# A change to a kernel

A Trainium2 kernel in Tile for eight cores. Each change is traced through the code before it is run; then its result is given, and at the end why.

## The inputs

From the reference program:

~~~python
D_MODEL = 2048
BATCH = 1
SEQ = 256
DEPTH = 2
GRID_W = 64
CTX_LEN = 256
GLA_HEADS = 4
GLA_DK = 256
GLA_DV = 256
GLA_KEY_W = GLA_HEADS * GLA_DK
GLA_VAL_W = GLA_HEADS * GLA_DV
GLA_GATE_RANK = 16
GLA_TAU = 16.0
GLA_CHUNK = 64
CONV_W = D_MODEL // 2
CONV_K = 3
POOL_W = D_MODEL
POOL_WINDOWS = (2, 4, 8, 16)
POOL_GROUP = POOL_W // len(POOL_WINDOWS)
E_SIZES = (GLA_KEY_W, GLA_VAL_W, GLA_GATE_RANK, GLA_GATE_RANK, GLA_KEY_W, GLA_VAL_W,
           CONV_W, CONV_W, CONV_W, CONV_W)
E_IN = sum(E_SIZES)
E_STATE_COLS = GLA_KEY_W + GLA_VAL_W + 2 * GLA_GATE_RANK
E_MIX = GLA_VAL_W + CONV_W
O_IN = 2 * POOL_W
LN_EPS = 1e-5
kernel_name = 'hybrid_gla_shortconv_pool_deepnorm_prefix'
_drawn_inputs = setup_float32
def setup_float32(seed: int = 0) -> dict:
    key = jax.random.key(0)
    ks = jax.random.split(key, 20)
    ne = (DEPTH + 1) // 2
    no = DEPTH // 2
    beta = (8.0 * DEPTH) ** -0.25
    def nrm(k, shape, s):
        return jax.random.normal(k, shape, jnp.float32) * s
    return {
        'x': nrm(ks[0], (BATCH, SEQ, D_MODEL), 1.0),
        'c': nrm(ks[1], (BATCH, D_MODEL), 1.0),
        'ctx': nrm(ks[2], (BATCH, CTX_LEN, D_MODEL), 1.0),
        'c_ctx': nrm(ks[3], (D_MODEL,), 1.0),
        'w_ada': nrm(ks[4], (DEPTH, D_MODEL, 3 * D_MODEL), 0.5 * D_MODEL ** -0.5),
        'b_ada': nrm(ks[5], (DEPTH, 3 * D_MODEL), 0.02),
        'ln_g': 1.0 + nrm(ks[6], (DEPTH, D_MODEL), 0.02),
        'ln_b': nrm(ks[7], (DEPTH, D_MODEL), 0.02),
        'w_in_e': nrm(ks[8], (ne, D_MODEL, E_IN), D_MODEL ** -0.5),
        'w_gate_f': nrm(ks[9], (ne, GLA_GATE_RANK, GLA_KEY_W), GLA_GATE_RANK ** -0.5),
        'b_gate_f': nrm(ks[10], (ne, GLA_KEY_W), 0.1),
        'w_gate_b': nrm(ks[11], (ne, GLA_GATE_RANK, GLA_KEY_W), GLA_GATE_RANK ** -0.5),
        'b_gate_b': nrm(ks[12], (ne, GLA_KEY_W), 0.1),
        'gla_norm_w': 1.0 + nrm(ks[13], (ne, GLA_DV), 0.02),
        'conv_w': nrm(ks[14], (ne, CONV_K, CONV_W), CONV_K ** -0.5),
        'w_out_e': nrm(ks[15], (ne, E_MIX, D_MODEL), beta * E_MIX ** -0.5),
        'w_in_o': nrm(ks[16], (no, D_MODEL, O_IN), D_MODEL ** -0.5),
        'w_pool': nrm(ks[17], (no, len(POOL_WINDOWS), POOL_GROUP, POOL_GROUP), POOL_GROUP ** -0.5),
        'pool_scale': 1.0 + nrm(ks[18], (no, POOL_W), 0.02),
        'w_out_o': nrm(ks[19], (no, POOL_W, D_MODEL), beta * POOL_W ** -0.5),
    }
def setup_float32(seed=0):
    import zlib
    import numpy as np
    out = dict(_drawn_inputs(seed))
    spreads = {}
    factors = {'ctx': 6.51,
     'c_ctx': 8.0,
     'b_ada': 6.833,
     'w_gate_f': 8.0,
     'b_gate_f': 8.0,
     'w_gate_b': 8.0,
     'b_gate_b': 8.0,
     'gla_norm_w': 48.163,
     'pool_scale': 49.293}
    for name, (base, spread) in spreads.items():
        noise = np.random.default_rng([zlib.crc32(name.encode()), seed]).standard_normal(out[name].shape)
        drawn = base * np.exp(spread * noise) if base else spread * noise
        out[name] = jnp.asarray(drawn.astype(out[name].dtype))
    for name, factor in factors.items():
        out[name] = (out[name] * factor).astype(out[name].dtype)
    return out
def setup_inputs():
    return {k: jnp.asarray(v).astype(jnp.bfloat16) for k, v in setup_float32(0).items()}
~~~

## The kernel

This version passes the check below. Parts that the changes do not touch are left out, as marked.

~~~python
import numpy as np
import ml_dtypes
from concourse import mybir
import concourse.bass as bass
from concourse.libnrt import PhysicalAddress, get_dma_mask_from_physical, logical_to_physical_core_id
BF = mybir.dt.bfloat16
F32 = mybir.dt.float32
ACT = mybir.ActivationFunctionType
ALU = mybir.AluOpType
AX = mybir.AxisListType
D = 2048
L = 256
KT = 16
EPS = 1e-5
ALPHA = 4.0 ** 0.25
SMALL = (1, 2, 4, 8, 16)
BIG = (32, 64, 128)
WINDOWS = (2, 4, 8, 16)
def input_shard_spec():
    every = ("core_a", "core_b", "hbm")
    return {
        "x": (None, None, every),
# ... lines 23 to 47 left out
def pool_table():
    tab = np.zeros((4, 128, 12), np.float32)
    for n, w in enumerate(WINDOWS):
        for r in range(4):
            lo = min(max(r - w // 2, 0), 4)
            hi = min(max(r + w - w // 2, 0), 4)
            for a in range(2):
                for half in range(2):
                    q = 2 * a + half
                    tab[n, 64 * half:64 * half + 64, 4 * a + r] = float(lo <= q < hi) - (hi - lo) * float(q == r)
            tab[n, :, 8 + r] = 1.0 / (hi - lo)
    return tab
def phys_of(arm, rank):
    base = arm.logical - arm.logical % 8
    return logical_to_physical_core_id(base + rank, arm.node_id_4)
def send_args(arm, rank):
    phys = phys_of(arm, rank)
    pa = PhysicalAddress.from_phys(phys, node_id=arm.node_id_4)
    return dict(pid=pa.pnc, routing_id=pa.rid, dma_engine_mask=get_dma_mask_from_physical(arm.pa.phys, phys))
def arrivals(arm, rank):
    return bin(get_dma_mask_from_physical(phys_of(arm, rank), arm.pa.phys)).count("1")
def kernel(tc, ins, outs):
    nc = tc.nc
# ... lines 71 to 75 left out
    PE, DVE, POOL, SP, SC = (mybir.EngineType.PE, mybir.EngineType.DVE, mybir.EngineType.Pool, mybir.EngineType.SP,
                             mybir.EngineType.Activation)
    sp = nc.sync.partition_id()
    with tc.sbuf_pool(name="sbuf", bufs=1) as pool, tc.psum_pool(name="psum", bufs=1) as ps, tc.manual_schedule():
        def sb(shape, dt, name, **kw):
            return pool.tile(shape, dt, name=name, **kw)
        def bank(name, i):
            return ps.tile([128, 512], F32, name=name, tag=f"bank{i}")
        def bankb(name, i):
            return ps.tile([128, 1024], BF, name=name, tag=f"bank{i}")
        mm = nc.tensor.matmul
        def warm(n):
            if n:
                w = bank("warm", 7)
                for _ in range(n):
                    mm(w[:], lhsT=wrm[:, 0:128], rhs=wrm[:], start=True, stop=True)
# ... lines 92 to 96 left out
        AB = sb([128, 2, 4, 256], BF, "AB")
        QG = sb([128, 2, 256], BF, "QG")
        CD = sb([128, 2, 2, 256], BF, "CD")
# ... lines 100 to 108 left out
        gat = [sb([128, 8, 256], BF, f"gat{t}") for t in range(2)]
        wie = ins["w_in_e"][0]
        wA = sb([128, KT, 288], BF, "wA", tag="wA")
        shared = [t[:] for t in (*uTx, uTc, AB, QG, CD, ya_all, yb_all, o_recv, mod1, *t_all, st1_all, z_recv, *z_all, st2_all, *gat)]
        UX, UX1, UC, SAX, SAC, SB, SCD, SYA, SO, SYB, SM1, ST0, ST1, SST1, SZ, SZ0, SZ1, SSA, SSB, SGA, SGB = range(21)
        with tc.collective(replica_groups=group, shared_outs=shared, sems=21) as cc:
            S = cc.sems
            incs = {}
            def bcast(i, dst, src, pat):
                incs[i] = (cc.remote_dma_broadcast_einops(dst, src, remote_sem=S[i], repeat=pat), dst)
            def arrive(i):
                cc.wait_inc(S[i], incs[i][0], acquire=[incs[i][1]])
            def swap(sends, waits):
                for arm in tc.SwitchCoreId([POOL], n=128):
                    r = arm.logical % 8
                    for i, dst, src in sends:
                        cc.remote_dma(dst(r % 2), src(r % 2), remote_sem=S[i], **send_args(arm, r ^ 1))
                    for i, dst, *n in waits:
                        cc.wait_inc(S[i], arrivals(arm, r ^ 1) * (n[0] if n else 1), acquire=[dst(r % 2)])
            DEP = mybir.DependencyInfo(mybir.DependencyClass.Sync, mybir.DependencyReason.DATA)
            big = []
            def ld(out, in_, after=None, eng=None):
                i = (eng or nc.sync).dma_start(out=out, in_=in_)
                if after is not None:
                    for a in (after if isinstance(after, (list, tuple)) else [after]):
                        tc.add_manual_dep(i.ins, a.ins.name, DEP, reason="pace")
                return i
            def ldw(out, in_, after=None):
                deps = [big[-2]] if len(big) >= 2 else []
                if after is not None:
                    deps += after if isinstance(after, list) else [after]
                big.append(ld(out, in_, after=deps))
            rows_c = sb([32, 128], BF, "rows_c")
            rows_b = sb([12, 128], BF, "rows_b")
            rows_v = sb([64, 128], BF, "rows_v")
            ident = sb([128, 128], BF, "ident")
            xo = sb([128, 2, 256], BF, "xo")
            co = sb([128, 2, 256], BF, "co")
            wada0 = sb([128, 2, KT, 256], BF, "wada0", tag="w16a")
            wB = sb([128, KT, 256], BF, "wB", tag="w8b")
            def halves(dst, src, after=None):
                v = src.rearrange("(k p) n -> p k n", p=128)
                for hh in range(2):
                    ldw(dst[:, 8 * hh:8 * hh + 8, :], v[:, 8 * hh:8 * hh + 8, :], after=after)
                    after = None
            pre = sb([128, 1], F32, "pre")
            mhalf = sb([128, 4], F32, "mhalf")
            nc.vector.memset(mhalf[:], -0.5)
            for i, (nm, n) in enumerate((("ln_g", 16), ("ln_b", 16))):
                ld(rows_v[16 * i:16 * i + 16, :], ins[nm][0].rearrange("(k p) -> k p", p=128), eng=nc.gpsimd)
            ld(rows_v[32:33, :], ins["b_gate_f"][0:1, :], eng=nc.gpsimd)
            ld(rows_v[33:34, :], ins["b_gate_b"][0:1, :], eng=nc.gpsimd)
            ld(rows_v[34:35, :], ins["gla_norm_w"][0:1, :], eng=nc.gpsimd)
            ld(rows_v[35:38, :], ins["conv_w"][0, :, :], eng=nc.gpsimd)
            ld(rows_v[38:40, :], ins["pool_scale"][0, :].rearrange("(k p) -> k p", p=128), eng=nc.gpsimd)
            wg_bf = sb([64, 2, 128], BF, "wg_bf")
            nc.gpsimd.memset(wg_bf[:], 0.0)
            for q in range(2):
                ld(wg_bf[32 * q:32 * q + 16, 0, :], ins["w_gate_f"][0, :, :], eng=nc.gpsimd)
                ld(wg_bf[32 * q + 16:32 * q + 32, 1, :], ins["w_gate_b"][0, :, :], eng=nc.gpsimd)
            wv0 = [ins["w_ada"][0, :, bass.ds(a * D + sp * 256, 256)].rearrange("(k p) n -> p k n", p=128) for a in range(2)]
            def ld_ada(a, hh):
                big.append(ld(wada0[:, a, 8 * hh:8 * hh + 8, :], wv0[a][:, 8 * hh:8 * hh + 8, :]))
            ld(wA[:, :, 256:288], wie[:, 2048:2080].rearrange("(k p) n -> p k n", p=128), eng=nc.scalar)
            ld(xo[:], ins["x"][0].rearrange("(a p) d -> p a d", p=128), eng=nc.scalar)
            ld_ada(0, 0)
            ld(rows_c[0:16, :], ins["c"][0].rearrange("(k p) -> k p", p=128), eng=nc.scalar)
            ld(rows_c[16:32, :], ins["c_ctx"][:].rearrange("(k p) -> k p", p=128), eng=nc.scalar)
            ld(ident[:], ident_d[:], eng=nc.scalar)
            nc.scalar.activation(pre[:], mhalf[:, 0:1], ACT.Silu)
            ld_ada(0, 1)
            acp_id = nc.scalar.partition_id()
            acp = acp_id % 2
            for l in range(2):
                ld(rows_b[6 * l:6 * l + 6, :], ins["b_ada"][l].rearrange("(a n) -> a n", a=3)[:, bass.ds(acp_id * 256, 256)].rearrange("a (k p) -> a k p", p=128), eng=nc.scalar)
            ld_ada(1, 0)
            ld_ada(1, 1)
            lnr = sb([4, 256], BF, "lnr")
            for i, nm in enumerate(("ln_g", "ln_b")):
                ld(lnr[2 * i:2 * i + 2, :], ins[nm][:, bass.ds(acp_id * 256, 256)], eng=nc.scalar)
            tab = sb([128, 12], F32, "tab")
            ld(tab[:], tab_d[bass.ds(acp_id // 2, 1), :, :].rearrange("o p c -> p (o c)"), eng=nc.scalar)
            par = sp % 2
            hd = sp // 2
            wAv = wie[:, bass.ds(par * 1024 + hd * 256, 256)].rearrange("(k p) n -> p k n", p=128)
            big.append(ld(wA[:, 0:8, 0:256], wAv[:, 0:8, :]))
            big.append(ld(wA[:, 8:12, 0:256], wAv[:, 8:12, :]))
            wrm = sb([128, 512], BF, "wrm")
            nc.vector.memset(wrm[:], 0.0)
            ones_bf = sb([128, 128], BF, "ones_bf")
            nc.vector.memset(ones_bf[:], 1.0)
            ones_f = sb([128, 256], F32, "ones_f")
            nc.vector.memset(ones_f[:], 1.0)
            for g in gat:
                nc.vector.memset(g[:], 0.0)
# ... lines 204 to 210 left out
            def own_T(v, raw):
                for j in range(2):
                    for a_ in range(2):
                        nc.tensor.transpose(xTv[v][:, j, 128 * a_:128 * a_ + 128], raw[:, a_, 128 * j:128 * j + 128], ident[:])
# ... lines 215 to 220 left out
            ax = sb([128, 2, 256], F32, "ax")
            for a, hh in ((0, 0), (0, 1), (1, 0), (1, 1)):
                for j in range(2):
                    for k in range(8 * hh, 8 * hh + 8):
                        mm(mp[:, 4 * a + 2 * j:4 * a + 2 * j + 2], lhsT=wada0[:, a, k, 128 * j:128 * j + 128], rhs=sil[:, k, :], start=a == 0 and j == 0 and k == 0, stop=k == KT - 1, skip_group_check=True)
                if (a, hh) == (0, 0):
                    nc.tensor.transpose(tp[:, 32:44], rows_b[:, :], ident[0:12, 0:12])
                    nc.vector.tensor_copy(out=cb[:], in_=tp[:, 32:44])
                    ts_(out=cb[:, 2:4], in0=cb[:, 2:4], scalar1=1.0, scalar2=None, op0=ALU.add)
                    ts_(out=cb[:, 8:10], in0=cb[:, 8:10], scalar1=1.0, scalar2=None, op0=ALU.add)
            nc.tensor.transpose(tp[:, 64:104], rows_v[0:40, :], ident[0:40, 0:40])
            lnp = [bank("lnp", 6), bank("lnp", 5)]
            for i, q in enumerate((0, 2, 1, 3)):
                mm(lnp[i // 2][:, 256 * (i % 2):256 * (i % 2) + 256], lhsT=ident[0:4, q:q + 1].to_broadcast([4, 128]), rhs=lnr[:], start=True, stop=True)
            warm(5)
            ms = sb([128, 4, 2], F32, "ms")
            mev = tt_(out=ms[:], in0=mp[:, 0:8].rearrange("p (t v) -> p t v", v=2), in1=cb[:, 0:4].unsqueeze(2).to_broadcast([128, 4, 2]), op=ALU.add)
            uo = [sb([128, 2, 256], BF, f"uo{v}") for v in range(2)]
            for j in range(2):
                xev = ts_(out=uo[0][:, j, :], in0=xTv[0][:, j, :], scalar1=ms[:, 2 + j, 0:1], scalar2=ms[:, j, 0:1], op0=ALU.mult, op1=ALU.add)
                bcast((UX, UX1)[j], uTx[j][:], uo[0][:, j, :], "R p f -> S p R f")
            nc.scalar.activation(pre[:], mhalf[:, 0:1], ACT.Softplus)
# ... lines 243 to 253 left out
            fold = sb([128, 64], F32, "fold")
            tt_(out=fold[:], in0=ident[:, 0:64], in1=ident[:, 64:128], op=ALU.add)
            mgt = sb([128, 2, 256], BF, "mgt")
            tt_(out=mgt[:].rearrange("p a (r c) -> p (a r) c", c=64), in0=fold[:].unsqueeze(1).to_broadcast([128, 8, 64]),
# ... lines 258 to 260 left out
            arrive(UX1)
            wBv = wie[:, bass.ds(2080 + par * 1024 + hd * 256, 256)].rearrange("(k p) n -> p k n", p=128)
            big.append(ld(wA[:, 12:16, 0:256], wAv[:, 12:16, :], after=xev))
            ld(co[:], ins["ctx"][0].rearrange("(a p) d -> p a d", p=128), after=xev)
            for hh in range(2):
                big.append(ld(wB[:, 8 * hh:8 * hh + 8, :], wBv[:, 8 * hh:8 * hh + 8, :], after=xev))
            wCD = sb([128, 2, KT, 256], BF, "wCD", tag="w16a")
            nla = [sb([128, 2, 256], F32, f"nla{v}") for v in range(2)]
            rT = [sb([64, 256], BF, f"rT{v}") for v in range(2)]
            gx = sb([128, 514], F32, "gx")
# ... lines 271 to 275 left out
            pend = []
            def fill(n):
                for _ in range(min(n, len(pend))):
                    f = pend.pop(0)
                    f()
            def ux(v, k):
                return uTx[k % 2][:, k // 2, :] if v == 0 else uTc[:, k // 2, k % 2, :]
            KORD = (list(range(0, 12, 2)), list(range(1, 12, 2)), list(range(12, KT)))
            def proj_a(v):
                aps = [bank("ap", 4), bank("ap", 5)]
                for ks in KORD:
                    for t in range(2):
                        for k in ks:
                            pend.append(lambda t=t, k=k: mm(aps[t][:, 0:288], lhsT=ux(v, k)[:, 128 * t:128 * t + 128], rhs=wA[:, k, :], start=k == 0, stop=k == KT - 1, skip_group_check=True))
                return aps
            def evac_r(v, aps):
                for t in range(2):
                    nc.vector.tensor_copy(out=rtk[v][:, t, 0:32], in_=aps[t][:, 256:288])
                    tt_(out=rtk[v][:, t, 32:64], in0=aps[t][:, 256:288], in1=rtk[v][:, t, 0:32], op=ALU.subtract)
            def evac_ab(v, aps):
                for t in range(2):
                    i = nc.scalar.copy(AB[:, bass.ds(acp, 1), 2 * v + t, :], aps[t][:, 0:256].unsqueeze(1))
                return i
            def gate_r(v):
                rp = bankb("rp", 1)
                for t in range(2):
                    nc.tensor.transpose(rp[0:64, 128 * t:128 * t + 128], rtk[v][:, t, :], ident[:])
                nc.scalar.copy(rT[v][:], rp[0:64, 0:256])
            def gate_zmm(v):
                zp = bank("zp", (2, 1)[v])
                for d in range(2):
                    mm(zp[:, 256 * d:256 * d + 256], lhsT=wg_bf[:, d, :], rhs=rT[v][:], start=True, stop=True)
                return zp
            def gate_act_z(v, zp):
                for d in range(2):
                    i = nc.scalar.activation(nla[v][:, d, :], zp[:, 256 * d:256 * d + 256], ACT.Softplus, scale=-1.0, bias=nbg[:, d:d + 1])
                return i
            def gate_scan(v):
                t = (gx, gc)[v]
                for d in range(2):
                    nc.vector.tensor_tensor_scan(out=t[:, 257 * d + 1:257 * d + 257], data0=ones_f[:], data1=nla[v][:, d, :], initial=0.0, op0=ALU.mult, op1=ALU.add)
            gop = gx[:, 1:513]
            gref = gx[:].rearrange("p (d w) -> p d w", w=257)
            dfs = {}
            def level_diff(s, eng=None):
                sub = (eng or nc.vector).tensor_tensor
                nb = 128 // s
                df = sb([128, 2, 256], F32, f"df{s}", tag="df", bufs=8)
                opv = gop.rearrange("p (d b h s) -> p d b h s", d=2, b=nb, h=2)
                dfv = df[:].rearrange("p d (b h s) -> p d b h s", b=nb, h=2)
                ref = gref[:, :, s:257:2 * s].unsqueeze(3).to_broadcast([128, 2, nb, s])
                sub(out=dfv[:, :, :, 0, :], in0=ref, in1=opv[:, :, :, 0, :], op=ALU.subtract)
                sub(out=dfv[:, :, :, 1, :], in0=opv[:, :, :, 1, :], in1=ref, op=ALU.subtract)
                dfs[s] = df
            des = {}
            kdec = sb([128, 2, 256], BF, "kdec")
            qdec = sb([128, 2, 256], BF, "qdec")
            tots = sb([128, 2], F32, "tots")
            def level_exp(s):
                des[s] = sb([128, 2, 256], BF, f"de{s}", tag="de", bufs=8)
                nc.scalar.activation(des[s][:], dfs[s][:], ACT.Exp, scale=-1.0 / 16)
            def projT(w, name, i):
                o = bank(name, i)
                for hh in range(2):
                    for m in range(2):
                        for k in range(8 * hh, 8 * hh + 8):
                            pend.append(lambda m=m, k=k: mm(o[:, 256 * m:256 * m + 256], lhsT=w[:, k, 128 * m:128 * m + 128], rhs=ux(0, k), start=k == 0 and m == 0, stop=k == KT - 1, skip_group_check=True))
                return o
            kqk = sb([128, 3, 256], BF, "kqk")
            kcx = sb([128, 256], BF, "kcx")
            W = {}
            def level_mul(s, eng=None):
                mul = (eng or nc.vector).tensor_tensor
                nb = 128 // s
                w = sb([128, 2, 256], BF, f"wl{s}", tag="wl", bufs=8)
                wvw = w[:].rearrange("p d (b h s) -> p d b h s", b=nb, h=2)
                dev = des[s][:].rearrange("p d (b h s) -> p d b h s", b=nb, h=2)
                kv = kqk[:].rearrange("p d (b h s) -> p d b h s", b=nb, h=2)
                for h in range(2):
                    mul(out=wvw[:, :, :, h, :], in0=dev[:, :, :, h, :], in1=kv[:, h:h + 2, :, h, :], op=ALU.mult)
                W[s] = w
            cmb = sb([128, 11, 64], BF, "cmb")
            lev_ps = {}
            def score_mm(s):
                w = W[s]
                if s == 128:
                    mm(ab[:, 0, 128:256], lhsT=w[:, 0, 0:128], rhs=w[:, 0, 128:256], start=True, stop=True)
                    mm(ab[:, 1, 0:128], lhsT=w[:, 1, 128:256], rhs=w[:, 1, 0:128], start=True, stop=True)
                elif s == 64:
                    for t in range(2):
                        o = 128 * t
                        mm(ab[0:64, t, o + 64:o + 128], lhsT=w[:, 0, o:o + 64], rhs=w[:, 0, o + 64:o + 128], start=True, stop=True)
                        mm(ab[64:128, t, o:o + 64], lhsT=w[:, 1, o + 64:o + 128], rhs=w[:, 1, o:o + 64], start=True, stop=True)
                elif s == 32:
                    for t in range(2):
                        for h in range(2):
                            o, p0 = 128 * t + 64 * h, 64 * h
                            mm(ab[p0:p0 + 64, t, o:o + 64], lhsT=w[:, 0, o:o + 64], rhs=w[:, 0, o:o + 64], start=True, stop=True)
                    for t in range(2):
                        for h in range(2):
                            o, p0 = 128 * t + 64 * h, 64 * h
                            mm(ab[p0 + 32:p0 + 64, t, o:o + 32], lhsT=w[:, 1, o + 32:o + 64], rhs=w[:, 1, o:o + 32], start=True, stop=True)
                else:
                    n = SMALL[::-1].index(s)
                    c = bank("cps", 2 + n % 2)[:, 0:192].rearrange("p (a c) -> p a c", a=3)
                    lev_ps[s] = c
                    for t in range(2):
                        for b in range(4):
                            o = 128 * t + 32 * b
                            for d in range(2):
                                mm(c[32 * b:32 * b + 32, d, 32 * t:32 * t + 32], lhsT=w[:, d, o:o + 32], rhs=w[:, d, o:o + 32], start=True, stop=True)
                            if s == 16:
                                mm(c[32 * b:32 * b + 32, 2, 32 * t:32 * t + 32], lhsT=kqk[:, 0, o:o + 32], rhs=kqk[:, 1, o:o + 32], start=True, stop=True)
            def score_mask(s):
                n = SMALL[::-1].index(s)
                lo, hi = (0, 3) if n == 0 else (2 * n + 1, 2 * n + 3)
                tt_(out=cmb[:, lo:hi, :].rearrange("p a (t c) -> p a t c", t=2), in0=lev_ps[s][:, 0:hi - lo, :].rearrange("p a (t c) -> p a t c", t=2), in1=masks[:, lo:hi, :].unsqueeze(2).to_broadcast([128, hi - lo, 2, 32]), op=ALU.mult)
            def score_sum(s):
                n = SMALL[::-1].index(s)
                lo, hi = (0, 3) if n == 0 else (2 * n + 1, 2 * n + 3)
                for i in range(lo, hi):
                    mm(red[:, 0:64], lhsT=ident[:], rhs=cmb[:, i, :], start=i == 0, stop=i == 10, skip_group_check=True)
            a0 = proj_a(0)
            fill(24)
            own_T(1, co)
            for j in range(2):
                if j == 0:
                    nc.scalar.activation(uo[1][:, j, :], xTv[1][:, j, :], ACT.Identity, scale=ms[:, 2 + j, 1:2], bias=ms[:, j, 1:2])
                else:
                    ts_(out=uo[1][:, j, :], in0=xTv[1][:, j, :], scalar1=ms[:, 2 + j, 1:2], scalar2=ms[:, j, 1:2], op0=ALU.mult, op1=ALU.add)
            bcast(UC, uTc[:], uo[1][:], "R p j f -> S p R j f")
            fill(32)
            evac_r(0, a0)
            bp = projT(wB, "bp", 6)
            fill(6)
            gate_r(0)
            abev = evac_ab(0, a0)
            swap([(SAX, lambda p: AB[:, p, 0:2, :], lambda p: AB[:, p, 0:2, :])], [])
            arrive(UC)
            wCv = wie[:, bass.ds(5152 - par * 1024 + hd * 256, 256)].rearrange("(k p) n -> p k n", p=128)
            fill(3)
            z0 = gate_zmm(0)
            zev = gate_act_z(0, z0)
            ldw(wCD[:, 0, 0:8, :], wCv[:, 0:8, :], after=[abev, zev])
            gate_scan(0)
            nc.scalar.activation(pre[:], mhalf[:, 0:1], ACT.Exp)
            level_diff(128, nc.gpsimd)
            level_diff(32)
            fill(64)
            bsend = sb([128, 256], BF, "bsend")
            nc.vector.tensor_copy(out=bsend[:], in_=bp[:, bass.ds((1 - dvp) * 256, 256)])
            level_diff(16)
            bev = nc.scalar.copy(QG[:, bass.ds(acp, 1), :], bp[:, bass.ds(acp * 256, 256)].unsqueeze(1))
            ldw(wCD[:, 0, 8:16, :], wCv[:, 8:16, :], after=bev)
            masks = sb([128, 11, 32], BF, "masks")
            ld(masks[:], mask_d[:])
            halves(wCD[:, 1], wie[:, bass.ds(6176 + par * 1024 + hd * 256, 256)])
            swap([(SB, lambda p: QG[:, p, :], lambda p: bsend[:])], [(SAX, lambda p: AB[:, 1 - p, 0:2, :])])
            woe = sb([128, KT, 256], BF, "woe")
            halves(woe, ins["w_out_e"][0])
            wpl = sb([128, 4, 256], BF, "wpl")
            for h in range(2):
                half = par if h == 0 else (1 - par)
                ld(wpl[:, 2 * h:2 * h + 2, :],
                   ins["w_pool"][0, bass.ds(hd, 1), bass.ds(half * 256, 256), bass.ds(par * 256, 256)].rearrange("o (k p) n -> p (o k) n", p=128))
            wgt0 = sb([128, KT, 256], BF, "wgt0", tag="w8")
            halves(wgt0, ins["w_ada"][0, :, bass.ds(2 * D + sp * 256, 256)])
            level_exp(32)
            level_exp(16)
            a1 = proj_a(1)
            fill(2)
            kp = bankb("kp", 3)
            for t in range(2):
                nc.tensor.transpose(kp[:, 128 * t:128 * t + 128], AB[:, 0, t, bass.ds(pep * 128, 128)], ident[:])
            fill(15)
            nc.vector.tensor_copy(out=kqk[:, 0, :], in_=kp[:, 0:256])
            nc.vector.tensor_copy(out=kqk[:, 2, :], in_=kp[:, 0:256])
            level_diff(8)
            level_exp(8)
            swap([], [(SB, lambda p: QG[:, 1 - p, :])])
# ... lines 456 to 465 left out
            score_mm(32)
            fill(5)
            score_mm(16)
            level_mul(8)
            level_diff(2)
            level_exp(2)
            fill(5)
            level_diff(1)
            score_mm(8)
            fill(64)
            evac_r(1, a1)
            cp_bank = projT(wCD[:, 0], "cp", 6)
            fill(3)
            level_exp(1)
            level_exp(128)
# ... lines 481 to 484 left out
            score_mask(16)
            fill(3)
            z1 = gate_zmm(1)
            dp_bank = projT(wCD[:, 1], "dp", 4)
            score_sum(16)
            gate_act_z(1, z1)
            nc.scalar.activation(pre[:], mhalf[:, 0:1], ACT.Exp)
            level_mul(128, nc.gpsimd)
            swap([(SAC, lambda p: AB[:, p, 2:4, :], lambda p: AB[:, p, 2:4, :])], [])
            wada1s = sb([128, 2, KT, 256], BF, "wada1s")
            level_mul(4)
            score_mask(8)
            score_mm(4)
            fill(3)
            score_sum(8)
            level_mul(2)
            score_mask(4)
            score_mm(2)
            fill(3)
            score_sum(4)
            level_mul(1)
            score_mask(2)
            score_mm(1)
            fill(3)
            score_sum(2)
            level_mul(64, nc.gpsimd)
            swap([], [(SAC, lambda p: AB[:, 1 - p, 2:4, :])])
            wav = [ins["w_ada"][1, :, bass.ds(a * D + sp * 256, 256)].rearrange("(k p) n -> p k n", p=128) for a in range(2)]
            for a, hh in ((1, 0),):
                ldw(wada1s[:, a, 8 * hh:8 * hh + 8, :], wav[a][:, 8 * hh:8 * hh + 8, :])
            score_mask(1)
            score_mm(128)
            fill(3)
            score_sum(1)
            score_mm(64)
            gate_scan(1)
            ts_(out=tots[:, 0:1], in0=gc[:, 256:257], scalar1=-1.0 / 16, scalar2=None, op0=ALU.mult)
            nc.scalar.activation(kdec[:, 1, :], gc[:, 257:513], ACT.Exp, scale=-1.0 / 16)
            nc.scalar.activation(kdec[:, 0, :], gc[:, 1:257], ACT.Exp, scale=1.0 / 16, bias=tots[:, 0:1])
            fill(8)
            kc = bankb("kc", 5)
            for t in range(2):
                nc.tensor.transpose(kc[:, 128 * t:128 * t + 128], AB[:, 0, 2 + t, bass.ds(pep * 128, 128)], ident[:])
            fill(4)
            st = [sb([128, 256], BF, f"st{i}") for i in range(2)]
            def abq(off):
                f = abf[:]
                return f[:, 0:512].rearrange("p (t w) -> p t w", t=4)[:, off:4 - off:3 - 2 * off, :]
            nc.scalar.copy(st[0][:].rearrange("p (t i) -> p t i", t=2), abq(0))
            nc.scalar.copy(st[1][:].rearrange("p (t i) -> p t i", t=2), abq(1))
            nc.scalar.activation(qdec[:, 0, :], gx[:, 1:257], ACT.Exp, scale=-1.0 / 16)
            nc.scalar.activation(qdec[:, 1, :], gx[:, 257:513], ACT.Exp, scale=1.0 / 16, bias=tots[:, 1:2])
            nc.gpsimd.tensor_tensor(out=qdec[:], in0=qdec[:], in1=kqk[:, 1:2, :].to_broadcast([128, 2, 256]), op=ALU.mult)
            tt_(out=kdec[:], in0=kdec[:], in1=kc[:, 0:256].unsqueeze(1).to_broadcast([128, 2, 256]), op=ALU.mult)
            ktp = bankb("ktp", 1)
            for d in range(2):
                for a in range(2):
                    nc.tensor.transpose(ktp[:, 128 * (2 * d + a):128 * (2 * d + a) + 128], kdec[:, d, 128 * a:128 * a + 128], ident[:])
            kdT = sb([128, 4, 128], BF, "kdT")
            nc.vector.tensor_copy(out=kdT[:], in_=ktp[:, 0:512].rearrange("p (t c) -> p t c", t=4))
            std = st[0][:].rearrange("p (t w) -> p t w", t=2)
            for b in range(4):
                nc.vector.tensor_copy(out=std[32 * b:32 * b + 32, :, 32 * b:32 * b + 32], in_=red[32 * b:32 * b + 32, 0:64].rearrange("p (t c) -> p t c", t=2))
            fill(4)
            s0p = bank("s0p", 5)
            s0 = sb([128, 2, 256], BF, "s0")
            for d in range(2):
                for a in range(2):
                    mm(s0p[:, 256 * d:256 * d + 256], lhsT=kdT[:, 2 * d + a, :], rhs=AB[:, 1, 2 + a, :], start=a == 0, stop=a == 1)
            nc.scalar.copy(s0[:], s0p[:].rearrange("p (d n) -> p d n", d=2))
            op = [bank("op", 1), bank("op", 3)]
            for t in range(2):
                mm(op[t][:, 0:256], lhsT=st[1][:, 128 * (1 - t):128 * (1 - t) + 128], rhs=AB[:, 1, 1 - t, :], start=True, stop=False)
                mm(op[t][:, 0:256], lhsT=st[0][:, 128 * t:128 * t + 128], rhs=AB[:, 1, t, :], start=False, stop=False)
            fill(2)
            for t in range(2):
                for d in range(2):
                    mm(op[t][:, 0:256], lhsT=qdec[:, d, 128 * t:128 * t + 128], rhs=s0[:, d, :], start=False, stop=d == 1)
            os_ = [sb([128, 256], BF, f"os{t}", tag="ws", bufs=4) for t in range(2)]
            nc.scalar.copy(os_[0][:], op[0][:, 0:256])
            oev = nc.vector.tensor_copy(out=os_[1][:], in_=op[1][:, 0:256])
            swap([(SO, lambda p, t=t: o_recv[:, 256 * t:256 * t + 256], lambda p, t=t: os_[t][:]) for t in range(2)], [(SO, lambda p: o_recv[:], 2)])
            wio = [sb([128, KT, 256], BF, "wio0", tag="w8b"), sb([128, KT, 288], BF, "wio1", tag="wA")]
            wiov = [ins["w_in_o"][0, :, bass.ds(a * D + sp * 256, 256)].rearrange("(k p) n -> p k n", p=128) for a in range(2)]
            def ld_wio(a, hh, after=None):
                ldw(wio[a][:, 8 * hh:8 * hh + 8, 0:256], wiov[a][:, 8 * hh:8 * hh + 8, :], after=after)
            ldw(wada1s[:, 1, 8:16, :], wav[1][:, 8:16, :], after=oev)
            ldw(wada1s[:, 0, 0:8, :], wav[0][:, 0:8, :])
            fill(64)
            cds = sb([128, 2, 256], BF, "cds", tag="wl", bufs=8)
            def evac_cd(i, b_):
                if i == 0:
                    nc.scalar.copy(cds[:, i, :], b_[:, bass.ds((1 - acp) * 256, 256)])
                else:
                    nc.vector.tensor_copy(out=cds[:, i, :], in_=b_[:, bass.ds((1 - dvp) * 256, 256)])
                return nc.scalar.copy(CD[:, bass.ds(acp, 1), i, :], b_[:, bass.ds(acp * 256, 256)].unsqueeze(1))
            evac_cd(0, cp_bank)
            gbs = sb([128, 256], F32, "gbs", tag="de", bufs=8)
            nc.scalar.activation(gbs[:], QG[:, 1, :], ACT.Silu)
            gw = sb([128, 256], F32, "gw", tag="de", bufs=8)
            nc.scalar.mul(gw[:], gbs[:], cols[:, 34:35])
            ssq = sb([128, 2], F32, "ssq")
            o_sum = [sb([128, 256], F32, f"o_sum{t}", tag="de", bufs=8) for t in range(2)]
            o_sq = sb([128, 256], F32, "o_sq", tag="de", bufs=8)
            for t in range(2):
                tt_(out=o_sum[t][:], in0=op[t][:, 0:256], in1=o_recv[:, 256 * t:256 * t + 256], op=ALU.add)
                nc.scalar.activation(o_sq[:], o_sum[t][:], ACT.Square, accum_out=ssq[:, t:t + 1])
            cdev = evac_cd(1, dp_bank)
            ldw(wada1s[:, 0, 8:16, :], wav[0][:, 8:16, :], after=cdev)
            sv = sb([128, 2], F32, "sv")
            ts_(out=sv[:], in0=ssq[:], scalar1=1.0 / 256, scalar2=EPS, op0=ALU.mult, op1=ALU.add)
            rr = sb([128, 2], F32, "rr")
            nc.gpsimd.tensor_tensor(out=rr[:], in0=sv[:], in1=mhalf[:, 0:2], op=ALU.pow)
            swap([(SCD, lambda p: CD[:, p], lambda p: cds[:])], [])
            on = sb([128, 2, 128], BF, "on")
            otp = bankb("otp", 2)
            gp = bank("gp", 5)
            def gate0(j):
                for k in range(KT):
                    mm(gp[:, j:j + 1], lhsT=wgt0[:, k, 128 * j:128 * j + 128], rhs=sil[:, k, 0:1], start=j == 0 and k == 0, stop=k == KT - 1, skip_group_check=True)
            def mod_mm(a, j):
                for k in range(KT):
                    mm(gp[:, 2 + 2 * a + j:3 + 2 * a + j], lhsT=wada1s[:, a, k, 128 * j:128 * j + 128], rhs=sil[:, k, 0:1], start=False, stop=k == KT - 1, skip_group_check=True)
            warm(3)
            gate0(0)
            gate0(1)
            for t in range(2):
                ts_(out=on[:, t, :], in0=o_sum[t][:, bass.ds(dvp * 128, 128)], scalar1=rr[:, t:t + 1], scalar2=None, op0=ALU.mult)
                nc.tensor.transpose(otp[:, 128 * t:128 * t + 128], on[:, t, :], ident[:])
            swap([], [(SCD, lambda p: CD[:, 1 - p])])
            uc = sb([128, 4, 64], F32, "uc", tag="de", bufs=8)
            cv = sb([128, 4, 64], F32, "cv", tag="de", bufs=8)
            nc.gpsimd.tensor_tensor(out=uc[:].rearrange("p r c -> p (r c)"), in0=CD[:, 0, 0, :], in1=CD[:, 0, 1, :], op=ALU.mult)
            stt(out=cv[:].rearrange("p r c -> p (r c)"), in0=CD[:, 0, 0, :], scalar=cols[:, 36:37], in1=CD[:, 0, 1, :], op0=ALU.mult, op1=ALU.mult)
            yb = sb([128, 256], BF, "yb")
            yev = tt_(out=yb[:], in0=otp[:, 0:256], in1=gw[:], op=ALU.mult)
            bcast(SYB, yb_all[:], yb[:], "R p f -> S p R f")
            mod_mm(1, 0)
            mod_mm(1, 1)
            mod_mm(0, 0)
            mod_mm(0, 1)
            warm(6)
            gas = sb([128, 256], F32, "gas", tag="de", bufs=8)
            nc.scalar.activation(gas[:], CD[:, 1, 1, :], ACT.Silu)
            gab = sb([128, 256], F32, "gab", tag="de", bufs=8)
            nc.gpsimd.tensor_tensor(out=gab[:], in0=gas[:], in1=CD[:, 1, 0, :], op=ALU.mult)
            stt(out=cv[:, :, 1:64], in0=uc[:, :, 0:63], scalar=cols[:, 35:36], in1=cv[:, :, 1:64], op0=ALU.mult, op1=ALU.add)
            stt(out=cv[:, :, 0:63], in0=uc[:, :, 1:64], scalar=cols[:, 37:38], in1=cv[:, :, 0:63], op0=ALU.mult, op1=ALU.add)
            ya = sb([128, 256], BF, "ya")
            yaev = tt_(out=ya[:], in0=gab[:], in1=cv[:].rearrange("p r c -> p (r c)"), op=ALU.mult)
            bcast(SYA, ya_all[:], ya[:], "R p f -> S p R f")
            gt0 = sb([128, 2], F32, "gt0")
            tt_(out=gt0[:], in0=gp[:, 0:2], in1=cb[:, 4:6], op=ALU.add)
            m1s = sb([128, 4], F32, "m1s")
            tt_(out=m1s[:], in0=gp[:, 2:6], in1=cb[:, 6:10], op=ALU.add)
            bcast(SM1, mod1[:], m1s[:], "R p a -> S p R a")
            ld_wio(0, 0, yaev)
            ld_wio(0, 1)
            arrive(SYB)
            o0 = [bank("o0", 0), bank("o0", 4)]
            for j in range(2):
                for r in range(8):
                    mm(o0[j][:, 0:256], lhsT=woe[:, r, 128 * j:128 * j + 128], rhs=yb_all[:, r, :], start=r == 0, stop=False)
            arrive(SYA)
            gmo = sb([128, 2], F32, "gmo")
            tt_(out=gmo[:], in0=m1s[:, 2:4], in1=cols[:, bass.ds(dv * 2, 2)], op=ALU.mult)
            gg = sb([128, 2], F32, "gg")
            tt_(out=gg[:], in0=gt0[:], in1=gmo[:], op=ALU.mult)
            axg = sb([128, 2, 256], F32, "axg", tag="df", bufs=8)
            for j in range(2):
                nc.scalar.mul(axg[:, j, :], ax[:, j, :], gmo[:, j:j + 1])
            tm = [sb([128, 256], BF, f"tm{j}") for j in range(2)]
            tf = [sb([128, 256], F32, f"tf{j}", tag="df", bufs=8) for j in range(2)]
            tsq = [sb([128, 256], BF, f"tsq{j}") for j in range(2)]
            tb = [sb([128, 256], BF, f"tb{j}") for j in range(2)]
            for j in range(2):
                for r in range(8):
                    mm(o0[j][:, 0:256], lhsT=woe[:, 8 + r, 128 * j:128 * j + 128], rhs=ya_all[:, r, :], start=False, stop=r == 7)
                tmev = stt(out=tm[j][:], in0=o0[j][:, 0:256], scalar=gg[:, j:j + 1], in1=axg[:, j, :], op0=ALU.mult, op1=ALU.add)
                bcast(ST0 + j, t_all[j][:], tm[j][:], "R p f -> S p R f")
            arrive(SM1)
# ... lines 666 to 669 left out
            tt_(out=gm[:, :, :, 1], in0=mod1[:, :, 2:4], in1=lnbc, op=ALU.mult)
            tt_(out=gm[:, :, :, 1], in0=gm[:, :, :, 1], in1=mod1[:, :, 0:2], op=ALU.add)
            gmb = sb([128, KT, 2], BF, "gmb")
            nc.vector.tensor_copy(out=gmb[:], in_=gm[:].rearrange("p r j c -> p (r j) c"))
            for j in range(2):
                stt(out=tf[j][:], in0=o0[j][:, 0:256], scalar=gt0[:, j:j + 1], in1=ax[:, j, :], op0=ALU.mult, op1=ALU.add)
                nc.scalar.activation(tsq[j][:], tf[j][:], ACT.Square)
                if j == 0:
                    nc.scalar.copy(tb[j][:], tf[j][:])
                else:
                    nc.vector.tensor_copy(out=tb[j][:], in_=tf[j][:])
            cst = [sb([128, 2, 2], BF, f"cst{a}") for a in range(2)]
            csc = [sb([2, 256], BF, f"csc{a}") for a in range(2)]
            def colsum(a):
                csp = bank("csp", (2, 7)[a])
                for m in range(2):
                    for k in range(KT):
                        mm(csp[:, 2 * m:2 * m + 2], lhsT=wio[a][:, k, 128 * m:128 * m + 128], rhs=gmb[:, k, :], start=k == 0, stop=k == KT - 1)
                nc.vector.tensor_copy(out=cst[a][:], in_=csp[:, 0:4].rearrange("p (m c) -> p m c", c=2))
            def colsum_t(a):
                ctp = bankb("ctp", (5, 1)[a])
                for m in range(2):
                    nc.tensor.transpose(ctp[0:2, 128 * m:128 * m + 128], cst[a][:, m, :], ident[:])
                nc.vector.tensor_copy(out=csc[a][:], in_=ctp[0:2, 0:256])
# ... lines 694 to 711 left out
            wada1g = sb([128, 2, KT, 256], BF, "wada1g", tag="w16a")[:, 0]
            halves(wada1g, ins["w_ada"][1, :, bass.ds(2 * D + sp * 256, 256)])
            arrive(ST0)
            arrive(ST1)
            arrive(SST1)
            xp = [bank("xp", 1), bank("xp", 3)]
            def xp_mm(j, t):
                for r in range(8):
                    mm(xp[t][:, 0:256], lhsT=t_all[j][:, r, 128 * t:128 * t + 128], rhs=wio[0][:, 2 * r + j, :], start=j == 0 and r == 0, stop=False, skip_group_check=True)
            xp_mm(0, 0)
            xp_mm(0, 1)
            def moments(src, name, k):
                tot = sb([128, 4], F32, name + "tot")
                nc.vector.tensor_reduce(out=tot[:], in_=src[:].rearrange("p r f -> p f r"), axis=AX.X, op=ALU.add)
                m2 = sb([128, 2], F32, name + "m2")
                stt(out=m2[:], in0=tot[:, 0:2], scalar=-k / (float(D) * D), in1=tot[:, 0:2], op0=ALU.mult, op1=ALU.mult)
                nmu = sb([128, 2], F32, name + "nmu")
                ts_(out=nmu[:], in0=tot[:, 0:2], scalar1=-1.0 / D, scalar2=None, op0=ALU.mult)
                ve = sb([128, 2], F32, name + "ve")
                stt(out=ve[:], in0=tot[:, 2:4], scalar=k / D, in1=m2[:], op0=ALU.mult, op1=ALU.add)
                ts_(out=ve[:], in0=ve[:], scalar1=0.0, scalar2=EPS * k, op0=ALU.max, op1=ALU.add)
                rstd = sb([128, 2], F32, name + "rstd")
# ... lines 734 to 744 left out
            def gfill(n):
                for _ in range(min(n, len(gpend))):
                    m, j, r = gpend.pop(0)
                    mm(gtp[m][:, 0:256], lhsT=wio[1][:, 2 * r + j, 128 * m:128 * m + 128], rhs=t_all[j][:, r, :], start=j == 0 and r == 0, stop=False, skip_group_check=True)
                    if j == 1 and r == 7:
                        mm(gtp[m][:, 0:256], lhsT=csc[1][:, 128 * m:128 * m + 128], rhs=nmT[:], start=False, stop=True, skip_group_check=True)
# ... lines 751 to 789 left out
            def gate_act(j):
                gpre = sb([128, 256], F32, f"gpre{j}", tag="df", bufs=8)
                tt_(out=gpre[:], in0=gtp[j][:, 0:256], in1=rb1[:], op=ALU.mult)
                nc.scalar.activation(gpre[:], gpre[:], ACT.Silu)
                stt(out=gs[j][:].rearrange("p (r c) -> p r c", r=4), in0=gpre[:].rearrange("p (r c) -> p r c", r=4), scalar=cols[:, 38 + j:39 + j], in1=invb, op0=ALU.mult, op1=ALU.mult)
            def pool_out(j):
                tt_(out=zz[j][:], in0=pp[j][:, 0:256], in1=gs[j][:], op=ALU.mult)
                bcast(SZ0 + j, z_all[j][:], zz[j][:], "R p f -> S p R f")
# ... lines 798 to 812 left out
            def residual(t):
                stt(out=a1[t][:], in0=a1r[:, 256 * t:256 * t + 256], scalar=nmu1[:, t:t + 1], in1=lna[:, 0, :], op0=ALU.add, op1=ALU.mult)
                stt(out=a1[t][:], in0=a1[t][:], scalar=rs1[:, t:t + 1], in1=lna[:, 1, :], op0=ALU.mult, op1=ALU.add)
# ... lines 816 to 866 left out
~~~

## The check

Each version is built for the chip and then run in the instruction-level simulator with its race detector on. The run must end, and the outputs must be finite and agree with the reference within bounds. A version can fail by a data race, a semaphore race, a deadlock, NaN or inf, wrong values, a read of memory that it has not written, or a refusal by the build. The simulator fills memory that was never written with NaN and refuses most reads of bytes that still belong to an earlier tile. Tile gives a tile its slot at its first write; tiles of one tag take their slots in the order in which the code first writes them, while other ready work may be reordered; a deadlock over slots is found when the kernel is built.

## Change 1, to the kernel above

~~~diff
--- before.py
+++ after.py
@@ -133,8 +133,9 @@
                     for a in (after if isinstance(after, (list, tuple)) else [after]):
                         tc.add_manual_dep(i.ins, a.ins.name, DEP, reason="pace")
                 return i
+            lag = [2]
             def ldw(out, in_, after=None):
-                deps = [big[-2]] if len(big) >= 2 else []
+                deps = [big[-lag[0]]] if len(big) >= lag[0] else []
                 if after is not None:
                     deps += after if isinstance(after, list) else [after]
                 big.append(ld(out, in_, after=deps))
@@ -312,8 +313,10 @@
                 return i
             def gate_scan(v):
                 t = (gx, gc)[v]
+                i = []
                 for d in range(2):
-                    nc.vector.tensor_tensor_scan(out=t[:, 257 * d + 1:257 * d + 257], data0=ones_f[:], data1=nla[v][:, d, :], initial=0.0, op0=ALU.mult, op1=ALU.add)
+                    i.append(nc.vector.tensor_tensor_scan(out=t[:, 257 * d + 1:257 * d + 257], data0=ones_f[:], data1=nla[v][:, d, :], initial=0.0, op0=ALU.mult, op1=ALU.add))
+                return i[0]
             gop = gx[:, 1:513]
             gref = gx[:].rearrange("p (d w) -> p d w", w=257)
             dfs = {}
@@ -415,9 +418,9 @@
             wCv = wie[:, bass.ds(5152 - par * 1024 + hd * 256, 256)].rearrange("(k p) n -> p k n", p=128)
             fill(3)
             z0 = gate_zmm(0)
-            zev = gate_act_z(0, z0)
-            ldw(wCD[:, 0, 0:8, :], wCv[:, 0:8, :], after=[abev, zev])
-            gate_scan(0)
+            gate_act_z(0, z0)
+            scev = gate_scan(0)
+            ldw(wCD[:, 0, 0:8, :], wCv[:, 0:8, :], after=[abev, scev])
             nc.scalar.activation(pre[:], mhalf[:, 0:1], ACT.Exp)
             level_diff(128, nc.gpsimd)
             level_diff(32)
@@ -429,15 +432,11 @@
             ldw(wCD[:, 0, 8:16, :], wCv[:, 8:16, :], after=bev)
             masks = sb([128, 11, 32], BF, "masks")
             ld(masks[:], mask_d[:])
+            lag[0] = 3
             halves(wCD[:, 1], wie[:, bass.ds(6176 + par * 1024 + hd * 256, 256)])
             swap([(SB, lambda p: QG[:, p, :], lambda p: bsend[:])], [(SAX, lambda p: AB[:, 1 - p, 0:2, :])])
             woe = sb([128, KT, 256], BF, "woe")
             halves(woe, ins["w_out_e"][0])
-            wpl = sb([128, 4, 256], BF, "wpl")
-            for h in range(2):
-                half = par if h == 0 else (1 - par)
-                ld(wpl[:, 2 * h:2 * h + 2, :],
-                   ins["w_pool"][0, bass.ds(hd, 1), bass.ds(half * 256, 256), bass.ds(par * 256, 256)].rearrange("o (k p) n -> p (o k) n", p=128))
             wgt0 = sb([128, KT, 256], BF, "wgt0", tag="w8")
             halves(wgt0, ins["w_ada"][0, :, bass.ds(2 * D + sp * 256, 256)])
             level_exp(32)
@@ -510,7 +509,7 @@
             level_mul(64, nc.gpsimd)
             swap([], [(SAC, lambda p: AB[:, 1 - p, 2:4, :])])
             wav = [ins["w_ada"][1, :, bass.ds(a * D + sp * 256, 256)].rearrange("(k p) n -> p k n", p=128) for a in range(2)]
-            for a, hh in ((1, 0),):
+            for a, hh in ((1, 0), (1, 1)):
                 ldw(wada1s[:, a, 8 * hh:8 * hh + 8, :], wav[a][:, 8 * hh:8 * hh + 8, :])
             score_mask(1)
             score_mm(128)
@@ -525,7 +524,7 @@
             kc = bankb("kc", 5)
             for t in range(2):
                 nc.tensor.transpose(kc[:, 128 * t:128 * t + 128], AB[:, 0, 2 + t, bass.ds(pep * 128, 128)], ident[:])
-            fill(4)
+            fill(6)
             st = [sb([128, 256], BF, f"st{i}") for i in range(2)]
             def abq(off):
                 f = abf[:]
@@ -545,7 +544,7 @@
             std = st[0][:].rearrange("p (t w) -> p t w", t=2)
             for b in range(4):
                 nc.vector.tensor_copy(out=std[32 * b:32 * b + 32, :, 32 * b:32 * b + 32], in_=red[32 * b:32 * b + 32, 0:64].rearrange("p (t c) -> p t c", t=2))
-            fill(4)
+            fill(6)
             s0p = bank("s0p", 5)
             s0 = sb([128, 2, 256], BF, "s0")
             for d in range(2):
@@ -568,8 +567,8 @@
             wiov = [ins["w_in_o"][0, :, bass.ds(a * D + sp * 256, 256)].rearrange("(k p) n -> p k n", p=128) for a in range(2)]
             def ld_wio(a, hh, after=None):
                 ldw(wio[a][:, 8 * hh:8 * hh + 8, 0:256], wiov[a][:, 8 * hh:8 * hh + 8, :], after=after)
-            ldw(wada1s[:, 1, 8:16, :], wav[1][:, 8:16, :], after=oev)
-            ldw(wada1s[:, 0, 0:8, :], wav[0][:, 0:8, :])
+            ldw(wada1s[:, 0, 0:8, :], wav[0][:, 0:8, :], after=oev)
+            ldw(wada1s[:, 0, 8:16, :], wav[0][:, 8:16, :])
             fill(64)
             cds = sb([128, 2, 256], BF, "cds", tag="wl", bufs=8)
             def evac_cd(i, b_):
@@ -590,7 +589,6 @@
                 tt_(out=o_sum[t][:], in0=op[t][:, 0:256], in1=o_recv[:, 256 * t:256 * t + 256], op=ALU.add)
                 nc.scalar.activation(o_sq[:], o_sum[t][:], ACT.Square, accum_out=ssq[:, t:t + 1])
             cdev = evac_cd(1, dp_bank)
-            ldw(wada1s[:, 0, 8:16, :], wav[0][:, 8:16, :], after=cdev)
             sv = sb([128, 2], F32, "sv")
             ts_(out=sv[:], in0=ssq[:], scalar1=1.0 / 256, scalar2=EPS, op0=ALU.mult, op1=ALU.add)
             rr = sb([128, 2], F32, "rr")
@@ -623,7 +621,7 @@
             mod_mm(1, 1)
             mod_mm(0, 0)
             mod_mm(0, 1)
-            warm(6)
+            warm(5)
             gas = sb([128, 256], F32, "gas", tag="de", bufs=8)
             nc.scalar.activation(gas[:], CD[:, 1, 1, :], ACT.Silu)
             gab = sb([128, 256], F32, "gab", tag="de", bufs=8)
@@ -640,6 +638,12 @@
             bcast(SM1, mod1[:], m1s[:], "R p a -> S p R a")
             ld_wio(0, 0, yaev)
             ld_wio(0, 1)
+            lag[0] = 2
+            wpl = sb([128, 4, 256], BF, "wpl")
+            for h in range(2):
+                half = par if h == 0 else (1 - par)
+                ld(wpl[:, 2 * h:2 * h + 2, :],
+                   ins["w_pool"][0, bass.ds(hd, 1), bass.ds(half * 256, 256), bass.ds(par * 256, 256)].rearrange("o (k p) n -> p (o k) n", p=128))
             arrive(SYB)
             o0 = [bank("o0", 0), bank("o0", 4)]
             for j in range(2):
~~~

### Trace

1. The hunks, in order.
 - `lag = [2]`; `ldw` now takes `big[-lag[0]]`. This touches pacing edges on the sync queue only.
 - `gate_scan` collects its two scans and returns the first. It touches `gx`/`gc` with unchanged shapes.
 - `gate_act_z(0, z0)` loses its name. The first `wCD` quarter (tag `w16a`) is issued after the scan, with `after=[abev, scev]`.
 - `lag[0] = 3` is set before `halves(wCD[:, 1], ...)`; the `wpl` block is removed there.
 - `wada1s` quarter (1,1) is loaded beside (1,0).
 - Two `fill(4)` become `fill(6)`; this affects `cp` (bank 6) and `dp` (bank 4).
 - Quarter (0,0) is loaded after `oev`, then (0,1) at once.
 - The load after `cdev` is removed.
 - `warm(6)` becomes `warm(5)`, bank 7.
 - After `ld_wio(0, 1)`, `lag[0] = 2` and the `wpl` tile with its two loads appear.

2. `ldw` and `lag`. The list is defined before the function and read at call time. At the first `ldw` call `big` holds four `ld_ada` loads, two for `wA`, then `wA` 12:16 and two for `wB`: 9 entries, so `big[-2]` exists. Under lag 3, `halves(wCD[:, 1])` starts with 11 entries, and `big[-3]` is entry 8, the second `wB` half, an earlier load on the same queue. Every index points backward, so no cycle can form from these edges.

3. Did the dropped edges carry correctness? A data DMA may finish before an earlier one, as the Trainium skill's page on DMA bandwidth and descriptors warns, so no queue order can replace them. The loads under lag 3 write `wCD[:, 1]`, `woe`, `wgt0`, `wada1s` and the first `wio0`. Their targets are disjoint slices of tiles, and each reader's dependency on its own load is recorded by Tile from the access history. Slot reuse (`w16a` after `wada0`, `w8b` after `wB`) goes through the release, which depends on all accessors. The edge is labelled `reason="pace"`, and the data hazards do not rest on it.

4. More loads in flight: could a semaphore count be met by a different DMA? The same Trainium skill page warns that two DMAs in flight sharing one semaphore can fill each other's count. Here no semaphore is written by hand for loads; Tile emits all of them and tracks eight hardware DMA processors in its clock. The change adds at most about one large load in flight and hand-writes no wait. The suspicion closes on Tile owning those waits.

5. `scev`. `i` is a list; `return i[0]` is the instruction object of the d=0 scan. `ld` iterates the list `deps` and uses `a.ins.name`, which an instruction object such as `oev` also supplies. The later call `gate_scan(1)` ignores the result. Its operands are unchanged: fp32 `gx`, `ones_f` and `nla`, all in SBUF.

6. Can the sync queue now lock? The `wCD[:, 0]` load waits for the scan on VectorE; the scan waits for `nla` from ScalarE; that waits for `zp`, from `rT[0]` and `wg_bf`; `rT` comes from `rtk`, from the `ap` banks, which need `wA` and `uTx`. `wA` was loaded earlier on the sync and scalar queues, and `uTx` arrives through the broadcasts. Nothing in that chain needs a sync load issued after it. `wCD[:, 0]` is first read by `projT(wCD[:, 0], "cp", 6)`, well after the scan. Reuse of `wada0`'s slot waits for the `mp` matmuls, which precede `mev`. No cycle.

7. `fill(6)` twice. Pending work: `cp` has 32 matmuls, `dp` 32. The printed fills on this queue are 3, 3, 3, 3, 3, 3, 8, then 4 and 4 before, 6 and 6 now, then 2 and 64; lines 481 to 484 are left out. That gives printed totals of 26 before the changed fills, then 32 and 38 rather than 30 and 34. So `dp` begins no later than the second changed fill, and the last `fill(64)` drains the remaining 24 of 64.

8. What does `dp` meet in bank 4? `dp` takes the tag at its first matmul, after `ap[0]` of `a1`, whose `evac_r(1, a1)` comes earlier; `z1` already requires `rtk[1]`. The next printed tile on that tag is `o0[1]`, far later, so first-write order is kept. The first `dp` matmul has `start=True` only for k=0, m=0; m=1 finds its bits clear and overwrites, in disjoint columns of one bank, and no other group opens there. The rows read, `wCD[:, 1, 0:8]`, are loaded earlier on sync with no wait on TensorE work after them. The interleaved writes of `ktp` and `s0p` go to banks 1 and 5.

9. `wada1s`: are all four quarters written? (1,0) and (1,1) at the early place, (0,0) and (0,1) after `oev`. Coverage is a=0,1 and hh=0,1, each once. `mod_mm(1, 0)` onward reads them later. The tile has its own tag, so the early (1,1) write overwrites nothing. Dropping `after=cdev` drops a pace edge on a load whose target nobody read; `cdev` remains an unused name.

10. (0,0) waits for `oev`, a VectorE copy of `op[1]`, which depends on `dp`-side fills only through TensorE order. Those fills need `wCD`, loaded earlier. It closes.

11. `warm(5)` writes a scratch bank with no reader of its values; one matmul fewer changes nothing else.

12. `wpl`. The name is now bound after `ld_wio(0, 1)`. The printed lines between the old and new places do not use it; lines 456 to 465 and 481 to 484 are left out. No printed line reads it; its use in the pool stage must lie in omitted lines. Both loads write all of [128, 4, 256], rows 0:2 and 2:4, from `par` and `hd`, sync-engine expressions, on the sync queue. The size is 2048 bytes per partition, unchanged. The load queues behind `ld_wio(0, 0, yaev)`; `yaev` comes from `gab` and `cv`, which need no `wpl`. The later reader is ordered by Tile's write tracking.

13. Setting `lag[0] = 2` there restores the old index for later loads, `wada1g` included.

14. Weighing: no step leaves a fault. The riskiest new access is the earlier `dp` accumulation into bank 4 reading `wCD[:, 1]`; `halves(wCD[:, 1], ...)`, issued long before it, and, for the bank, the release of `ap[0]` of `a1`, which depends on all accessors, close it. The forecast is that the version passes, with slight doubt over the omitted lines.

Verdict before the run: it passes the check (chance of passing: 90 in 100).

### Result

The version passed the check.

## Why change 1 passed

A near version read memory that it had not written, or went out of bounds:

~~~text
concourse.bass_interp.WorkerFailure: Worker process crashed during simulation: 1 (exit code 1), 2 (exit code 1), 3 (exit code 1), 4 (exit code 1), 5 (exit code 1), 6 (exit code 1), 7 (exit code 1), 8 (exit code 1)
Worker 1 raised RuntimeError: Attempt to read data for sbuf tensor nla0_311 (id: 57) accessed memory that's uninitialized
(The other workers' errors are in this exception's `raised`, and on stderr.)
~~~

From that version to this one:

~~~diff
--- before.py
+++ after.py
@@ -416,9 +416,9 @@
             swap([(SAX, lambda p: AB[:, p, 0:2, :], lambda p: AB[:, p, 0:2, :])], [])
             arrive(UC)
-            scev = gate_scan(0)
             wCv = wie[:, bass.ds(5152 - par * 1024 + hd * 256, 256)].rearrange("(k p) n -> p k n", p=128)
             fill(3)
             z0 = gate_zmm(0)
             gate_act_z(0, z0)
+            scev = gate_scan(0)
             ldw(wCD[:, 0, 0:8, :], wCv[:, 0:8, :], after=[abev, scev])
             nc.scalar.activation(pre[:], mhalf[:, 0:1], ACT.Exp)
~~~

The place where this could most easily have broken is the moved scan. `gate_scan(0)` reads `nla[0]` through `data1=nla[v][:, d, :]`, and the only printed writer of that tile is `gate_act_z(0, z0)`, whose Softplus activation fills `nla[v][:, d, :]` for d=0 and d=1. In this version `scev = gate_scan(0)` stands directly after `gate_act_z(0, z0)`. Tile therefore records the scan's read after the activation's write, orders VectorE behind ScalarE, and `scev` exists when `ldw(wCD[:, 0, 0:8, :], wCv[:, 0:8, :], after=[abev, scev])` uses it.

The near version had the same call ahead of `z0 = gate_zmm(0)` and `gate_act_z(0, z0)`. Dependencies follow the order in which the code issues accesses, so a read traced before its write gets no edge to it; the scan ran over bytes never written. The message names that tile: "sbuf tensor nla0_311 ... accessed memory that's uninitialized". The rule comes from the code's order and the message.

The other risk, fewer or later pacing edges, is harmless here: `wada1s` still receives all four quarters before `mod_mm(1, 0)`, and `wpl` keeps both loads.

On a chip. No chip run of this version is shown, and a pass in the simulator leaves that open.

The trace in hindsight. The forecast was right. Steps 5 and 6 decided it: step 6 sets the chain scan, `nla`, `zp`, `rT`, which is the order that the near version broke, though no step says outright that the scan must follow `gate_act_z`.

Step 7 holds on the printed lines: after `projT(wCD[:, 0], "cp", 6)`, `fill(3)` stands six times before `fill(8)`, so the listed fills sum to 26. Its "remaining 24 of 64" holds: 38 plus the 2 of `fill(2)` leaves 24.

Step 10 holds as well: `op[1]` reads nothing that the `dp` matmuls write, so only TensorE's queue order puts it behind those fills, and their `wCD` loads are issued earlier.

Step 12 rested on left-out lines for `wpl`'s reader; the pass settles that doubt.

To carry over. When a change moves a producer or consumer call to obtain an instruction for a pacing edge, check that each tile it reads has its writer issued earlier in the code, because Tile orders a read only behind writes already traced.
